# A change to a kernel

A Trainium2 kernel in Tile. Each change is traced through the code before it is run; then its result is given, and at the end why.

## The inputs

From the reference program:

~~~python
D_MODEL = 1024
BATCH = 1
SEQ = 256
DEPTH = 2
N_A = (DEPTH + 1) // 2
N_B = DEPTH // 2
HEAD_DIM = 64
A_GROUPS = 3
A_HEADS_PER_GROUP = 5
A_HEADS = A_GROUPS * A_HEADS_PER_GROUP
A_WIDTH = A_HEADS * HEAD_DIM
DILATED_PATTERNS = ((128, 1), (512, 4), (2048, 16))
QUERY_BLOCK = 128
ROT_DIM = HEAD_DIM // 4
ROPE_THETA = 500000.0
NEG_INF = -1e30
CHUNK = 128
GMLP_HALF = 2 * D_MODEL
GMLP_GROUPS = 8
N_EXPERT_GROUPS = 4
EXPERTS_PER_GROUP = 4
N_EXPERTS = N_EXPERT_GROUPS * EXPERTS_PER_GROUP
TOP_K_INNER = 2
D_EXPERT = 256
EPS = 1e-6
kernel_name = "hybrid_dilated_attn_gmlp_hmoe_encoder"
_drawn_inputs = setup_inputs
def setup_inputs(seed: int = 0) -> dict:
    key = jax.random.key(seed)
    ks = jax.random.split(key, 24)
    f32 = jnp.float32
    def nrm(k, shape, fan_in, s=1.0):
        return jax.random.normal(k, shape, f32) * (s * fan_in ** -0.5)
    def gain(k, shape):
        return 1.0 + 0.02 * jax.random.normal(k, shape, f32)
    D = D_MODEL
    return {
        "x": jax.random.normal(ks[0], (BATCH, SEQ, D), f32),
        "c": jax.random.normal(ks[1], (BATCH, D), f32),
        "norm_mix": gain(ks[2], (DEPTH, D)),
        "norm_ffn": gain(ks[3], (DEPTH, D)),
        "w_ada": nrm(ks[4], (DEPTH, D, 6 * D), D, 0.5),
        "b_ada": 0.01 * jax.random.normal(ks[5], (DEPTH, 6 * D), f32),
        "a_w_qkv": nrm(ks[6], (N_A, D, 3 * A_WIDTH), D),
        "a_w_o": nrm(ks[7], (N_A, A_WIDTH, D), A_WIDTH),
        "b_w_in": nrm(ks[8], (N_B, D, 2 * GMLP_HALF), D),
        "b_v_gain": gain(ks[9], (N_B, GMLP_HALF)),
        "b_w_s": nrm(ks[10], (N_B, GMLP_GROUPS, CHUNK, CHUNK), CHUNK),
        "b_b_s": 1.0 + 0.01 * jax.random.normal(ks[11], (N_B, GMLP_GROUPS, CHUNK), f32),
        "b_w_o": nrm(ks[12], (N_B, GMLP_HALF, D), GMLP_HALF),
        "r_w_group": nrm(ks[13], (DEPTH, D, N_EXPERT_GROUPS), D),
        "r_b_group": 0.01 * jax.random.normal(ks[14], (DEPTH, N_EXPERT_GROUPS), f32),
        "r_w_expert": nrm(ks[15], (DEPTH, N_EXPERT_GROUPS, D, EXPERTS_PER_GROUP), D),
        "r_b_expert": 0.01 * jax.random.normal(ks[16], (DEPTH, N_EXPERT_GROUPS, EXPERTS_PER_GROUP), f32),
        "e_w_gate": nrm(ks[17], (DEPTH, N_EXPERTS, D, D_EXPERT), D),
        "e_w_up": nrm(ks[18], (DEPTH, N_EXPERTS, D, D_EXPERT), D),
        "e_w_down": nrm(ks[19], (DEPTH, N_EXPERTS, D_EXPERT, D), D_EXPERT),
        "final_norm": gain(ks[20], (D,)),
    }
def setup_inputs(seed=0):
    import zlib
    import numpy as np
    out = dict(_drawn_inputs(seed))
    spreads = {}
    factors = {'norm_mix': 4.728,
     'norm_ffn': 3.771,
     'b_ada': 2.864,
     'b_v_gain': 8.0,
     'b_b_s': 8.0,
     'r_b_group': 5.013,
     'r_b_expert': 8.0,
     'final_norm': 2.951}
    for name, (base, spread) in spreads.items():
        noise = np.random.default_rng([zlib.crc32(name.encode()), seed]).standard_normal(out[name].shape)
        drawn = base * np.exp(spread * noise) if base else spread * noise
        out[name] = __import__('jax').numpy.asarray(drawn.astype(out[name].dtype))
    for name, factor in factors.items():
        out[name] = (out[name] * factor).astype(out[name].dtype)
    return out
~~~

## The kernel

This version passes the check below. Parts that the changes do not touch are left out, as marked.

~~~python
from contextlib import ExitStack
import concourse.bass as bass
import concourse.tile as tile
from concourse import mybir
from concourse._compat import with_exitstack
F32 = mybir.dt.float32
F32R = mybir.dt.float32r
BF16 = mybir.dt.bfloat16
I32 = mybir.dt.int32
U32 = mybir.dt.uint32
AF = mybir.ActivationFunctionType
OP = mybir.AluOpType
AX = mybir.AxisListType
PSUM = bass.MemoryType.PSUM
P = 128
D = 1024
T = 256
DC = D // P
NB = T // P
NH = 15
HD = 64
NE = 16
CAP = 64
NEG = -1e30
EPS = 1e-6
POS = (0, 2, 1)
W8, W4, K1 = 16, 8, 10
C_ID, C_TRI, C_IOTA, C_I4, C_COS, C_SIN, C_FOLD, C_N = 0, 128, 256, 320, 324, 340, 356, 388
K_B, K_NORM, K_VG, K_N = 0, 96, 128, 144
@with_exitstack
def encoder(ctx: ExitStack, tc: tile.TileContext, a: dict, out: bass.AP, dbg=None):
    nc = tc.nc
    ctx.enter_context(tc.manual_schedule())
    const = ctx.enter_context(tc.tile_pool(name="const", bufs=1))
    w8 = ctx.enter_context(tc.tile_pool(name="w8", bufs=W8))
    w4 = ctx.enter_context(tc.tile_pool(name="w4", bufs=W4))
    k1 = ctx.enter_context(tc.tile_pool(name="k1", bufs=K1))
    sm = ctx.enter_context(tc.tile_pool(name="sm", bufs=3))
    ps = ctx.enter_context(tc.tile_pool(name="ps", bufs=1, space=PSUM))
    def big(name, shape=(P, 2048), dt=F32):
        return w8.tile(list(shape), dt, name=name, tag="w8")
    def mid(name, shape=(P, D), dt=F32):
        return w4.tile(list(shape), dt, name=name, tag="w4")
    def small(name, shape=(P, T), dt=F32):
        return k1.tile(list(shape), dt, name=name, tag="k1")
    def warm(n):
        p = bank("warm")
        for _ in range(n):
            mm(p, zeros[:, 0:P], zeros, start=True, stop=True)
    def load(name, src, shape=(P, 2048)):
        t = big(name, shape)
        nc.sync.dma_start(t, src)
        return t
    def bank(name, shape=(P, 512)):
        return ps.tile(list(shape), F32, name=name, tag="b", bufs=4)
    def bank2(name, shape=(P, 1024)):
        return ps.tile(list(shape), F32, name=name, tag="s", bufs=2)
    mm = nc.tensor.matmul
    V, S, G = nc.vector, nc.scalar, nc.gpsimd
    def rows(src, n):
        return bass.AP(tensor=src.tensor, offset=src.offset, ap=[[0, P], [1, n]])
    X = [const.tile([P, D], F32, name=f"X{b}") for b in range(NB)]
    cact = const.tile([P, D], F32, name="cact")
    cst = const.tile([P, C_N], F32, name="cst")
# ... lines 65 to 68 left out
    cols = const.tile([P, K_N], F32, name="cols")
    nc.scalar.dma_start(cols, a["cols"])
    bp1 = const.tile([P, 96], F32, name="bp1")
    wr = const.tile([P, 2, DC, 32], F32, name="wr")
    rb = const.tile([P, 40], F32, name="rb")
    ident = cst[:, C_ID:C_ID + P]
    iota = cst[:, C_IOTA:C_IOTA + CAP]
    iota4 = cst[:, C_I4:C_I4 + 4]
    junk = const.tile([P, D], BF16, name="junk")
    nhalf = const.tile([P, 1], F32, name="nhalf")
    G.memset(nhalf, -0.5)
    tri = const.tile([P, P], BF16, name="tri")
    G.tensor_copy(tri, cst[:, C_TRI:C_TRI + P])
    ones = const.tile([P, P], BF16, name="ones")
    G.memset(ones, 1.0)
    zeros = const.tile([P, 512], BF16, name="zeros")
    G.memset(zeros, 0.0)
    LG = const.tile([P, NB, 8], F32, name="LG")
    G.memset(LG, NEG)
    LS = const.tile([P, NB, 8], F32, name="LS")
    G.memset(LS, NEG)
    modc = [const.tile([P, 48], F32, name=f"modc{l}") for l in range(2)]
    GS = {}
    ada_next = [0]
    gt = {}
    def ada_cols(l, i):
        if i < 8:
            return (i, 8 + i)
        if i < 12:
            return (16 + 2 * (i - 8), 17 + 2 * (i - 8))
        if i < 20:
            return (24 + i - 12, 32 + i - 12)
        return (40 + 2 * (i - 20), 41 + 2 * (i - 20))
    def gains(l, f, j0, j1):
        if (l, f) not in GS:
            GS[l, f] = (const.tile([P, DC], F32, name=f"G{l}{f}"), const.tile([P, DC], F32, name=f"B{l}{f}"))
        g, b = GS[l, f]
        sh, sc = (24, 32) if f else (0, 8)
        kb = K_B + 48 * l
        kn = K_NORM + 16 * l + 8 * f
        for j in [slice(j0, j1)]:
            o = lambda base: slice(base + j0, base + j1)
            V.tensor_tensor(g[:, j], modc[l][:, o(sc)], bp1[:, o(48 * l + sc)], op=OP.add)
            V.tensor_tensor(g[:, j], g[:, j], cols[:, o(kn)], op=OP.mult)
            V.tensor_tensor(b[:, j], modc[l][:, o(sh)], cols[:, o(kb + sh)], op=OP.add)
    def row_gate(l, f):
        c0 = 40 if f else 16
        col = sm.tile([P, DC], F32, name="gcol")
        V.tensor_tensor(col, modc[l][:, c0:c0 + 8], cols[:, K_B + 48 * l + c0:K_B + 48 * l + c0 + 8], op=OP.add)
        g = const.tile([P, D], F32, name=f"gt{l}{f}", tag="gt", bufs=2)
        for h in range(2):
            p = bank("pgt", (P, 4, P))
            for j in range(4):
                nc.tensor.transpose(p[:, j, :], col[:, 4 * h + j:4 * h + j + 1].to_broadcast([P, P]), ident)
            S.activation(g[:, h * 512:(h + 1) * 512], p.rearrange("p a b -> p (a b)"), AF.Copy)
        gt[l, f] = g
    def ada(n):
        for _ in range(n):
            if ada_next[0] >= 48:
                return
            l, i = divmod(ada_next[0], 24)
            ada_next[0] += 1
            ada_tile(l, i, load("wada", a["w_ada"][l, i]))
            if i == 7 and l > 0:
                gains(l, 0, 0, 8)
            elif i == 19:
                gains(l, 1, 0, 8)
    def ada_tile(l, i, w):
        for h, c in enumerate(ada_cols(l, i)):
            V.scalar_tensor_tensor(junk, w[:, h * D:(h + 1) * D], 1.0, cact, op0=OP.mult, op1=OP.mult,
                                   accum_out=modc[l][:, c:c + 1])
    def rstd_of(src, b):
        ss = sm.tile([P, 2], F32, name="ss")
        S.activation(junk, src, AF.Square, scale=1.0 / 32.0, accum_out=ss[:, 0:1])
        V.tensor_scalar_add(ss[:, 1:2], ss[:, 0:1], EPS)
        r = sm.tile([P, 1], F32, name="rstd")
        G.tensor_tensor(r, ss[:, 1:2], nhalf, op=OP.pow)
        return r
    def transpose_rows(xn, b, evac):
        for h in range(2):
            p = bank("ptr", (P, 4, P))
            for j in range(4):
                nc.tensor.transpose(p[:, j, :], xn[:, (4 * h + j) * P:(4 * h + j + 1) * P], ident)
            evac(b, h, p)
    def split(w, n, eng, m=P):
        hi, lo = mid("whi", dt=F32R), mid("wlo", dt=F32R)
        S.activation(hi[:m, :n], w, AF.Copy)
        eng.tensor_tensor(lo[:m, :n], w, hi[:m, :n].bitcast(F32), op=OP.subtract)
        return hi, lo
    def residual(y, g, b):
        t = mid("rt")
        for n in range(2):
            sl = slice(n * 512, (n + 1) * 512)
            V.tensor_tensor(t[:, sl], y[:, sl], g[:, sl], op=OP.mult)
            (V if n else G).tensor_tensor(X[b][:, sl], X[b][:, sl], t[:, sl], op=OP.add)
    RT = {}
    def router_prep(l):
        g, bb = GS[l, 1]
        wg = const.tile([P, DC, 32], F32, name="wg", tag="wg", bufs=1)
        V.tensor_tensor(wg, wr[:, l], g[:, :, None].to_broadcast([P, DC, 32]), op=OP.mult)
        p = bank("plb", (P, 20))
        for k in range(DC):
            mm(p, bb[:, k:k + 1].to_broadcast([P, P]), wr[:, l, k, 0:20], start=(k == 0), stop=(k == 7))
        lb = sm.tile([P, 20], F32, name="lb", bufs=1)
        V.tensor_tensor(lb, p, rb[:, 20 * l:20 * l + 20], op=OP.add)
        RT[l] = (wg, lb)
    def three(x, w):
        return ((x[0], w[0]), (x[0], w[1]), (x[1], w[0]))
    def attention():
# ... lines 178 to 183 left out
        def evac(b, h, p):
            o = xnT[:, 4 * h:4 * h + 4, b * P:(b + 1) * P]
            if h:
                V.tensor_copy(o, p)
            else:
                S.activation(o, p, AF.Copy)
# ... lines 190 to 195 left out
        def acc(b, n):
            return pq[b, n][:, :480] if n < 2 else pk[b][:, (n - 2) * 512:(n - 2) * 512 + 480]
        def project(o, j, w):
            for b in range(NB):
                for i, (x_, w_) in enumerate(three(hx, w)):
                    for n in range(2):
                        mm(o(b, n), x_[:, j, b * P:(b + 1) * P], w_[:, n * 480:(n + 1) * 480],
                           start=(j == 0 and i == 0), stop=(j == 7 and i == 2))
# ... lines 204 to 219 left out
        QK = [big("QK", (P, 30, HD)) for b in range(NB)]
# ... lines 221 to 229 left out
        VV = big("VV", (P, NB, 960))
        QT = [big("QT", (P, 8, T)) for _ in range(2)]
        def rope(b):
            r1, r2 = QK[b][:, :, 0:8], QK[b][:, :, 8:16]
            cos = cst[:, None, C_COS + 8 * b:C_COS + 8 * b + 8].to_broadcast([P, 30, 8])
            sin = cst[:, None, C_SIN + 8 * b:C_SIN + 8 * b + 8].to_broadcast([P, 30, 8])
            t = mid("rope", (P, 4, 30, 8))
            V.tensor_tensor(t[:, 0], r1, cos, op=OP.mult)
            V.tensor_tensor(t[:, 1], r2, sin, op=OP.mult)
            V.tensor_tensor(t[:, 2], r2, cos, op=OP.mult)
            V.tensor_tensor(t[:, 3], r1, sin, op=OP.mult)
            V.tensor_tensor(r1, t[:, 0], t[:, 1], op=OP.subtract)
            V.tensor_tensor(r2, t[:, 2], t[:, 3], op=OP.add)
        def turn_qk(b, u):
            p = bank2("pT", (P, 8, P))
            for c in range(8):
                w = P if c < 7 else HD
                src = QK[b].rearrange("p h d -> p (h d)")[:, u * 960 + c * P:u * 960 + c * P + w]
                nc.tensor.transpose(p[:w, c, :], src, ident)
            sl = slice(b * P, (b + 1) * P)
            S.activation(QT[u][:, 0:7, sl], p[:, 0:7, :], AF.Copy)
            V.tensor_copy(QT[u][:HD, 7, sl], p[:HD, 7, :])
# ... lines 252 to 275 left out
        def score(s):
            h, qb = divmod(s, 2)
            p = bank2("pS")
            for g in range(3):
                i = 3 * h + g
                r = slice((i % 2) * HD, (i % 2) * HD + HD)
                mm(p[:, POS[g] * T:(POS[g] + 1) * T], QT[0][r, i // 2, qb * P:(qb + 1) * P], QT[1][r, i // 2, :],
                   start=True, stop=True)
            return p
        def soften(s, p):
            e = mid("prob", (P, 768))
            mn = sm.tile([P, 1], F32, name="mn")
            V.tensor_tensor_reduce(e, p[:, :768], mask[:, s % 2, :], -0.125, -NEG, OP.add, OP.min, mn)
            tot[s] = sm.tile([P, 1], F32, name="tot")
            S.activation(e, e, AF.Exp, bias=mn, scale=-1.0, accum_out=tot[s])
            prob[s] = e
        def normalise(s):
            ri = sm.tile([P, 1], F32, name="ri")
            V.reciprocal(ri, tot.pop(s))
            V.tensor_scalar_mul(prob[s], prob[s], ri)
        def turn(s):
            h, qb = divmod(s, 2)
            if qb == 0:
                PT[h] = big("PT", (P, 6, T))
            e = prob.pop(s)
            for u in range(2):
                p = bank("pP", (P, 3, P))
                for c in range(3):
                    k = (3 * u + c) * P
                    nc.tensor.transpose(p[:, c, :], e[:, k:k + P], ident)
                S.activation(PT[h][:, 3 * u:3 * u + 3, qb * P:(qb + 1) * P], p, AF.Copy)
# ... lines 307 to 321 left out
        def load_wo(i):
            if i < 3:
                wo[i] = load("wo", a["w_o"][2 * i * P:(2 * i + 2) * P, :].rearrange("(k p) d -> p k d", p=P), (P, 2, D))
            else:
                wo[i] = big("wo", (P, 2, D))
                nc.sync.dma_start(wo[i][:, 0, :], a["w_o"][6 * P:7 * P, :])
                nc.sync.dma_start(wo[i][:HD, 1, :], a["w_o"][7 * P:7 * P + HD, :])
        def split_wo(c):
            m = P if c < 7 else HD
            return split(wo[c // 2][:m, c % 2, :], D, G, m)
# ... lines 332 to 362 left out
        for b in range(NB):
            for c in (6, 7):
                proj_out(y, b, ox, ws[c], c, P if c < 7 else HD, False, c == 7)
            residual(y[b], gt[0, 0], b)
    def proj_out(y, b, x, w, c, m, first, last):
        for i, (x_, w_) in enumerate(three(x, w)):
            for n in range(2):
                mm(y[b][:, n * 512:(n + 1) * 512], x_[:m, c, b * P:(b + 1) * P], w_[:m, n * 512:(n + 1) * 512],
                   start=(first and i == 0), stop=(last and i == 2))
    def gating():
        g, bb = GS[1, 0]
        hx = (big("hhi", (P, DC, T), F32R), big("hlo", (P, DC, T), F32R))
        rs = [rstd_of(X[b], b) for b in range(NB)]
        xn = [mid("xn") for b in range(NB)]
        for b in range(NB):
            V.tensor_scalar_mul(xn[b], X[b], rs[b])
        def evac(b, h, p):
            t = mid("hk", (P, 4, P))
            for j in range(4):
                k = 4 * h + j
                if j % 2:
                    S.activation(t[:, j, :], p[:, j, :], AF.Identity, bias=bb[:, k:k + 1], scale=g[:, k:k + 1])
                else:
                    V.tensor_scalar(t[:, j, :], p[:, j, :], g[:, k:k + 1], bb[:, k:k + 1],
                                    op0=OP.mult, op1=OP.add)
            o = hx[0][:, 4 * h:4 * h + 4, b * P:(b + 1) * P]
            S.activation(o, t, AF.Copy)
            V.tensor_tensor(hx[1][:, 4 * h:4 * h + 4, b * P:(b + 1) * P], t, o.bitcast(F32), op=OP.subtract)
        for b in range(NB):
            transpose_rows(xn[b], b, evac)
        win, ws = {}, {}
        def fetch(i):
            if i < 32:
                t = i // 2
                if i % 2 == 0:
                    win[t] = load("win", a["w_in"][t])
                ws[i] = split(win[t][:, (i % 2) * D:(i % 2 + 1) * D], D, G)
                if i % 2:
                    del win[t]
        wo, wos = {}, {}
        def fetch_o(c):
            if c < 16:
                if c % 2 == 0:
                    wo[c // 2] = load("bwo", a["b_wo"][c // 2], (P, 2, D))
                wos[c] = split(wo[c // 2][:, c % 2, :], D, G)
        vv = [big("vv") for b in range(NB)]
        st = [sm.tile([P, 4, 6], F32, name="bst") for b in range(NB)]
        fetch(0)
        fetch(1)
        for n in range(4):
            pv = [bank("pvv") for b in range(NB)]
            for q in range(4):
                i = 4 * n + q
                fetch(i + 2)
                w = ws.pop(i)
                for b in range(NB):
                    for k in range(2):
                        kc = 2 * q + k
                        for u, (x_, w_) in enumerate(three(hx, w)):
                            mm(pv[b], x_[:, kc, b * P:(b + 1) * P], w_[:, k * 512:(k + 1) * 512],
                               start=(kc == 0 and u == 0), stop=(kc == 7 and u == 2))
            for b in range(NB):
                S.activation(vv[b][:, n * 512:(n + 1) * 512], pv[b], AF.Gelu)
                V.bn_stats(st[b][:, n, :], vv[b][:, n * 512:(n + 1) * 512])
            ada(2)
        for b in range(NB):
            mv = sm.tile([P, 2], F32, name="bmv")
            V.bn_aggr(mv, st[b].rearrange("p a b -> p (a b)"))
            r = sm.tile([P, 2], F32, name="lrs")
            V.tensor_scalar_add(r[:, 0:1], mv[:, 1:2], EPS)
            G.tensor_tensor(r[:, 1:2], r[:, 0:1], nhalf, op=OP.pow)
            V.tensor_scalar(vv[b], vv[b], mv[:, 0:1], r[:, 1:2], op0=OP.subtract, op1=OP.mult)
        wb = big("wb", (P, 2, 8, P))
        wsb, bsb = wb[:, 0], wb[:, 1]
        nc.sync.dma_start(wsb, a["w_s"])
        nc.sync.dma_start(bsb, rows(a["b_s"], D))
        gx = ([big("ghi", (P, 8, T), F32R) for _ in range(2)], [big("glo", (P, 8, T), F32R) for _ in range(2)])
        uT = {}
        def gate_chunk(c):
            p = bank("pvs", (P, T))
            for b in range(NB):
                mm(p[:, b * P:(b + 1) * P], vv[b][:, c * P:(c + 1) * P], wsb[:, c // 2, :], start=True, stop=True)
            t = small("gch", (P, NB, P))
            V.scalar_tensor_tensor(t, p.rearrange("p (b q) -> p b q", b=NB), cols[:, K_VG + c:K_VG + c + 1],
                                   bsb[:, c // 2:c // 2 + 1, :].to_broadcast([P, NB, P]), op0=OP.mult, op1=OP.add)
            tf = t.rearrange("p b q -> p (b q)")
            V.tensor_tensor(tf, tf, uT[c // 4][:, c % 4, :], op=OP.mult)
            hi = gx[0][c // 8][:, c % 8, :]
            S.activation(hi, tf, AF.Copy)
            V.tensor_tensor(gx[1][c // 8][:, c % 8, :], tf, hi.bitcast(F32), op=OP.subtract)
        for n in range(4):
            pu = [bank("pu", (P, 2, T)) for _ in range(2)]
            for q in range(4):
                i = 16 + 4 * n + q
# ... lines 457 to 460 left out
                for k in range(2):
                    kc = 2 * q + k
                    for f in range(4):
                        for u, (x_, w_) in enumerate(three(hx, w)):
                            mm(pu[f // 2][:, f % 2, :], w_[:, k * 512 + f * P:k * 512 + (f + 1) * P], x_[:, kc, :],
                               start=(kc == 0 and u == 0 and f % 2 == 0), stop=(kc == 7 and u == 2),
                               skip_group_check=True)
                if n > 0:
                    gate_chunk(4 * (n - 1) + q)
            uT[n] = mid("uT", (P, 4, T))
            for u in range(2):
                S.activation(uT[n][:, 2 * u:2 * u + 2, :], pu[u], AF.Gelu)
            ada(1)
        y = [bank2("y") for b in range(NB)]
        for c in range(16):
# ... lines 476 to 478 left out
            if 2 <= c < 5:
                gate_chunk(11 + c)
            xg = (gx[0][c // 8], gx[1][c // 8])
            for b in range(NB):
                if c < 14:
# ... lines 484 to 494 left out
    def experts(l):
        g, bb = GS[l, 1]
# ... lines 497 to 518 left out
        L = sm.tile([P, NB, 16], F32, name="L", bufs=1)
        for b in range(NB):
            mm(pt[:, b, :], lt[:, b * P:(b + 1) * P], cst[:, C_FOLD:C_FOLD + 32], start=True, stop=True)
        for b in range(NB):
            V.scalar_tensor_tensor(LG[:, b, 0:4], pt[:, b, 0:4], rs[b], lb[:, 0:4], op0=OP.mult, op1=OP.add)
        for b in range(NB):
            V.scalar_tensor_tensor(L[:, b, :], pt[:, b, 4:20], rs[b], lb[:, 4:20], op0=OP.mult, op1=OP.add)
        xnf = big("xnf", (P, NB, D))
        xhi = big("xhi", (P, NB, D), F32R)
        xlo = big("xlo", (P, NB, D), F32R)
        for b in range(NB):
            S.activation(xnf[:, b, :], X[b], AF.Copy, scale=rs[b])
            S.activation(xhi[:, b, :], X[b], AF.Copy, scale=rs[b])
            G.tensor_tensor(xlo[:, b, :], xnf[:, b, :], xhi[:, b, :].bitcast(F32), op=OP.subtract)
        m8 = sm.tile([P, 2, NB, 8], F32, name="m8", bufs=1)
        i8 = sm.tile([P, 2, NB, 8], U32, name="i8", bufs=1)
        for b in range(NB):
            V.max(m8[:, 0, b, :], LG[:, b, :])
        for b in range(NB):
            V.max_index(i8[:, 0, b, :], m8[:, 0, b, :], LG[:, b, :])
        fi = sm.tile([P, 3, NB], F32, name="fi", bufs=1)
        V.tensor_copy(fi[:, 0, :], i8[:, 0, :, 0])
        ohg = sm.tile([P, NB, 4], F32, name="ohg", bufs=1)
        i4 = iota4[:, None, :].to_broadcast([P, NB, 4])
        V.tensor_tensor(ohg, i4, fi[:, 0, :, None].to_broadcast([P, NB, 4]), op=OP.is_equal)
        tmp = sm.tile([P, NB, 4, 4], F32, name="tmp", bufs=1)
        for b in range(NB):
            V.tensor_tensor(tmp[:, b], L[:, b, :].rearrange("p (g e) -> p e g", e=4),
                            ohg[:, b, None, :].to_broadcast([P, 4, 4]), op=OP.mult)
        V.tensor_reduce(LS[:, :, 0:4], tmp, axis=AX.X, op=OP.add)
        for b in range(NB):
            V.max(m8[:, 1, b, :], LS[:, b, :])
        for b in range(NB):
            V.max_index(i8[:, 1, b, :], m8[:, 1, b, :], LS[:, b, :])
        V.tensor_copy(fi[:, 1:3, :], i8[:, 1, :, 0:2].rearrange("p b k -> p k b"))
        oh = sm.tile([P, 2, NB, 4], F32, name="oh", bufs=1)
        for k in range(2):
            V.tensor_tensor(oh[:, k], i4, fi[:, 1 + k, :, None].to_broadcast([P, NB, 4]), op=OP.is_equal)
        ain = sm.tile([P, NB, 4], F32, name="ain", bufs=1)
        V.tensor_tensor(ain, oh[:, 0], oh[:, 1], op=OP.add)
        a16 = sm.tile([P, NB, 4, 4], BF16, name="a16", bufs=1)
        for b in range(NB):
            V.tensor_tensor(a16[:, b], ohg[:, b, :, None].to_broadcast([P, 4, 4]),
                            ain[:, b, None, :].to_broadcast([P, 4, 4]), op=OP.mult)
        af = a16.rearrange("p b g e -> p b (g e)")
        pr = bank("pr", (P, NB, NE))
        mm(pr[:, 0, :], tri, af[:, 0, :], start=True, stop=True)
        mm(pr[:, 1, :], ones, af[:, 0, :], start=True, stop=False)
        mm(pr[:, 1, :], tri, af[:, 1, :], start=False, stop=True)
        rk = sm.tile([P, NB, NE], F32, name="rk", bufs=1)
        V.tensor_tensor(rk, pr, af, op=OP.mult)
        sel = big("sel", (P, NB, NE, CAP), F32R)
        for h in range(2):
            for b in range(NB):
                es = slice(8 * h, 8 * h + 8)
                V.tensor_tensor(sel[:, b, es, :], iota[:, None, :].to_broadcast([P, 8, CAP]),
                                rk[:, b, es, None].to_broadcast([P, 8, CAP]), op=OP.is_equal)
        z = sm.tile([P, NB, 5], F32, name="z", bufs=1)
        V.tensor_tensor(z[:, :, 0:4], LG[:, :, 0:4], m8[:, 0, :, 0:1].to_broadcast([P, NB, 4]), op=OP.subtract)
        V.tensor_tensor(z[:, :, 4:5], m8[:, 1, :, 1:2], m8[:, 1, :, 0:1], op=OP.subtract)
        S.activation(z, z, AF.Exp)
        dn = sm.tile([P, 2, NB], F32, name="dn", bufs=1)
        V.tensor_reduce(dn[:, 0, :], z[:, :, 0:4], axis=AX.X, op=OP.add)
        V.tensor_scalar_add(dn[:, 1, :], z[:, :, 4], 1.0)
        V.reciprocal(dn, dn)
        V.tensor_tensor(dn[:, 0, :], dn[:, 0, :], dn[:, 1, :], op=OP.mult)
        V.tensor_tensor(dn[:, 1, :], dn[:, 0, :], z[:, :, 4], op=OP.mult)
        for k in range(2):
            V.tensor_tensor(oh[:, k], oh[:, k], dn[:, k, :, None].to_broadcast([P, NB, 4]), op=OP.mult)
        V.tensor_tensor(oh[:, 0], oh[:, 0], oh[:, 1], op=OP.add)
        gate = sm.tile([P, NB, 4, 4], F32, name="gate", bufs=1)
        for b in range(NB):
            V.tensor_tensor(gate[:, b], ohg[:, b, :, None].to_broadcast([P, 4, 4]),
                            oh[:, 0, b, None, :].to_broadcast([P, 4, 4]), op=OP.mult)
        gf = gate.rearrange("p b g e -> p b (g e)")
        sg = big("sg", (P, NB, NE, CAP))
        for h in range(4):
            for b in range(NB):
                es = slice(4 * h, 4 * h + 4)
                G.tensor_tensor(sg[:, b, es, :], sel[:, b, es, :].bitcast(F32),
                                gf[:, b, es, None].to_broadcast([P, 4, CAP]), op=OP.mult)
        pc = bank("pc", (P, NE))
        for b in range(NB):
            mm(pc, ones, af[:, b, :], start=(b == 0), stop=(b == 1))
        mc = sm.tile([P, 2, 8], F32, name="mc", bufs=1)
        V.tensor_reduce(mc[:, 0, :], pc.rearrange("p (q e) -> p q e", e=2), axis=AX.X, op=OP.max)
        nx = sm.tile([P, 8], I32, name="nx", bufs=1)
        V.tensor_scalar(mc[:, 1, :], mc[:, 0, :], CAP + 0.5, None, op0=OP.is_gt)
        V.scalar_tensor_tensor(mc[:, 1, :], mc[:, 0, :], 2 * CAP + 0.5, mc[:, 1, :], op0=OP.is_gt, op1=OP.add)
        V.scalar_tensor_tensor(nx, mc[:, 0, :], 3 * CAP + 0.5, mc[:, 1, :], op0=OP.is_gt, op1=OP.add)
        self_ = sel.rearrange("p b e c -> p b (e c)")
        sgf = sg.rearrange("p b e c -> p b (e c)")
        xeT, wts, pgu = {}, {}, {}
        def gather(q, part=None):
            if not part:
                xeT[q] = big("xeT", (P, DC, T))
            for h in range(4) if part is None else (2 * part, 2 * part + 1):
                p = bank("pg", (P, 2, T))
                for u in range(2):
                    d = 2 * h + u
                    for b in range(NB):
                        for xi, x_ in enumerate((xhi, xlo)):
                            mm(p[:, u, :], x_[:, b, d * P:(d + 1) * P], self_[:, b, q * T:(q + 1) * T],
                               start=(b == 0 and xi == 0), stop=(b == 1 and xi == 1), skip_group_check=True)
                for u in range(2):
                    d = 2 * h + u
                    if u:
                        S.activation(xeT[q][:, d, :], p[:, u, :], AF.Identity, bias=bb[:, d:d + 1],
                                     scale=g[:, d:d + 1])
                    else:
                        V.tensor_scalar(xeT[q][:, d, :], p[:, u, :], g[:, d:d + 1], bb[:, d:d + 1],
                                        op0=OP.mult, op1=OP.add)
        def weights(p, part):
            if part == 0:
                wts[p] = {}
                for k2 in range(2):
                    for e in range(2):
                        wts[p][e, k2] = load("wgu", a["e_gu"][l, 2 * p + e, k2])
            else:
                for e in range(2):
                    wts[p][e] = load("wdn", a["e_dn"][l, 2 * p + e], (P, 2, D))
        def gate_up(p, o, x, c0, k0, k1):
            for k in range(k0, k1):
                for e in range(2):
                    mm(o[e * CAP:(e + 1) * CAP, :], x[:, k, c0 + e * CAP:c0 + (e + 1) * CAP],
                       wts[p][e, k // 4][:, (k % 4) * 512:(k % 4 + 1) * 512], start=(k == 0), stop=(k == 7),
                       skip_group_check=True)
        def slots(src):
            t = bank("pst", (P, T))
            for b in range(NB):
                nc.tensor.transpose(t[:, b * P:(b + 1) * P], src(b), ident)
            gs_ = sm.tile([P, 1], F32, name="gs", bufs=4)
            S.activation(junk[:, :T], t, AF.Copy, accum_out=gs_)
            st = small("ST", dt=F32R)
            V.tensor_scalar(st, t, 0.0, None, op0=OP.is_gt)
            return gs_, st
        def activate(o, gs_):
            s = small("silu")
            S.activation(s, o[:, 0:T], AF.Silu)
            V.scalar_tensor_tensor(s, o[:, T:2 * T], gs_, s, op0=OP.mult, op1=OP.mult)
            return s
        def turn(s):
            t = bank("pat", (P, 2, P))
            for f in range(2):
                nc.tensor.transpose(t[:, f, :], s[:, f * P:(f + 1) * P], ident)
            o = small("atT", (P, 2, P))
            V.tensor_copy(o, t)
            return o
        def down(p, at):
            hi, lo = mid("yhi", dt=F32R), mid("ylo", dt=F32R)
            for n in range(2):
                t = bank("pd")
                for f in range(2):
                    for e in range(2):
                        mm(t[e * CAP:(e + 1) * CAP, :], at[:, f, e * CAP:(e + 1) * CAP],
                           wts[p][e][:, f, n * 512:(n + 1) * 512], start=(f == 0), stop=(f == 1),
                           skip_group_check=True)
                sl = slice(n * 512, (n + 1) * 512)
                S.activation(hi[:, sl], t, AF.Copy)
                V.tensor_tensor(lo[:, sl], t, hi[:, sl].bitcast(F32), op=OP.subtract)
            return hi, lo
        y = [bank2("y") for b in range(NB)]
        def scatter(st, Y, first, last):
            for b in range(NB):
                for xi in range(2):
                    for n in range(2):
                        mm(y[b][:, n * 512:(n + 1) * 512], st[:, b * P:(b + 1) * P],
                           Y[xi][:, n * 512:(n + 1) * 512], start=(first and xi == 0),
                           stop=(last and xi == 1), skip_group_check=True)
        def extra(p):
            v = nc.values_load(nx[0:1, p:p + 1], min_val=0, max_val=3)
            with tc.If(v > 0):
                rx = sm.tile([P, NB, 2], F32, name="rx", bufs=1)
                V.tensor_copy(rx, rk[:, :, 2 * p:2 * p + 2])
                with tc.For_i(0, v, 1):
                    V.tensor_scalar_add(rx, rx, -float(CAP))
                    sx = small("sx", (P, NB, 2, CAP), F32R)
                    gx = small("gx", (P, NB, 2, CAP))
                    for b in range(NB):
                        V.tensor_tensor(sx[:, b], iota[:, None, :].to_broadcast([P, 2, CAP]),
                                        rx[:, b, :, None].to_broadcast([P, 2, CAP]), op=OP.is_equal)
                        V.tensor_tensor(gx[:, b], sx[:, b].bitcast(F32),
                                        gf[:, b, 2 * p:2 * p + 2, None].to_broadcast([P, 2, CAP]), op=OP.mult)
                    sxf = sx.rearrange("p b e c -> p b (e c)")
                    gxf = gx.rearrange("p b e c -> p b (e c)")
                    xe = mid("xe", (P, DC, P))
                    for d in range(DC):
                        t = bank("pgx", (P, P))
                        for b in range(NB):
                            for xi, x_ in enumerate((xhi, xlo)):
                                mm(t, x_[:, b, d * P:(d + 1) * P], sxf[:, b, :], start=(b == 0 and xi == 0),
                                   stop=(b == 1 and xi == 1))
                        V.tensor_scalar(xe[:, d, :], t, g[:, d:d + 1], bb[:, d:d + 1], op0=OP.mult, op1=OP.add)
                    gs_, st = slots(lambda b: gxf[:, b, :])
                    o = bank("pgux")
                    gate_up(p, o, xe, 0, 0, 8)
                    scatter(st, down(p, turn(activate(o, gs_))), False, False)
        gather(0)
        nxt = slots(lambda b: sgf[:, b, 0:P])
        for b in range(NB):
            for n in range(2):
                mm(y[b][:, n * 512:(n + 1) * 512], zeros[:, 0:P], zeros, start=True, stop=False,
                   skip_group_check=True)
        prev = None
        weights(0, 0)
        for p in range(8):
            gs_, st = nxt
            weights(p, 1)
            pgu[p] = bank("pgu")
            gate_up(p, pgu[p], xeT[p // 2], (p % 2) * P, 0, 8)
            act = activate(pgu[p], gs_)
            if p + 1 < 8:
                nxt = slots(lambda b: sgf[:, b, (p + 1) * P:(p + 2) * P])
            if p < 6:
                gather(p // 2 + 1, p % 2)
            at = turn(act)
            if prev:
                scatter(*prev, False, False)
            prev = (st, down(p, at))
            if p < 7:
                weights(p + 1, 0)
            extra(p)
            if p == 5:
                row_gate(l, 1)
        scatter(*prev, False, True)
        for b in range(NB):
            residual(y[b], gt[l, 1], b)
    attention()
    if dbg: dbg("X_attn", X)
    experts(0)
# ... lines 749 to 753 left out
    fn = const.tile([P, D], F32, name="fn", tag="gt", bufs=2)
    nc.scalar.dma_start(fn, rows(a["final_norm"], D))
    for b in range(NB):
        r = rstd_of(X[b], b)
        o = big("o", (P, D))
        V.scalar_tensor_tensor(o, X[b], r, fn, op0=OP.mult, op1=OP.mult)
        nc.sync.dma_start(out[b * P:(b + 1) * P, :], o)
def _layout(np, i):
    f = lambda n: np.asarray(i[n])
    ada = f("w_ada").transpose(0, 2, 1).reshape(2, 6, DC, P, D)
    tiles = []
    for s in (0, 3):
        tiles.append(np.stack([ada[:, s], ada[:, s + 1]], axis=3))
        tiles.append(ada[:, s + 2].reshape(2, 4, 2, P, D).transpose(0, 1, 3, 2, 4))
    w_ada = np.concatenate(tiles, axis=1).reshape(2, 24, P, 2 * D)
    perm = [g * 5 + h for h in range(5) for g in range(3)]
    qkv = f("a_w_qkv")[0].reshape(D, 3, NH, HD)[:, :, perm, :].reshape(DC, P, 3, NH * HD)
    w_qk = qkv[:, :, 0:2].reshape(DC, P, 2 * NH * HD)
    w_v = qkv[:, :, 2].reshape(4, 2, P, NH * HD).transpose(0, 2, 1, 3)
    w_o = f("a_w_o")[0].reshape(NH, HD, D)[perm].reshape(NH * HD, D)
# ... lines 774 to 776 left out
    b_wo = f("b_w_o")[0].reshape(8, 2, P, D).transpose(0, 2, 1, 3)
    gu = np.stack([f("e_w_gate"), f("e_w_up")], axis=3).reshape(2, NE, 2, 4, P, 512)
    e_gu = gu.transpose(0, 1, 2, 4, 3, 5).reshape(2, NE, 2, P, 2048)
    e_dn = f("e_w_down").reshape(2, NE, 2, P, D).transpose(0, 1, 3, 2, 4).reshape(2, NE, P, 2048)
    w_r = np.zeros((P, 2, DC, 32), np.float32)
    w_r[..., 0:4] = f("r_w_group").reshape(2, DC, P, 4).transpose(2, 0, 1, 3)
    w_r[..., 4:20] = f("r_w_expert").transpose(0, 2, 1, 3).reshape(2, DC, P, 16).transpose(2, 0, 1, 3)
    rb = np.concatenate([f("r_b_group"), f("r_b_expert").reshape(2, 16)], axis=1).reshape(1, 40)
    col = lambda v, n: v.reshape(n, P).T
    cols = np.concatenate([col(f("b_ada").reshape(-1), 96)]
                          + [col(f(n)[l], DC) for l in range(2) for n in ("norm_mix", "norm_ffn")]
# ... lines 788 to 807 left out
def kernel(**inputs):
    import numpy as np
    import concourse.bacc as bacc
    from concourse.bass_utils import run_bass_kernel_spmd
    arrays = _layout(np, inputs)
    nc = bacc.Bacc("TRN2", target_bir_lowering=False, num_devices=1)
    a = {n: nc.dram_tensor(n, v.shape, F32, kind="ExternalInput").ap() for n, v in arrays.items()}
    out = nc.dram_tensor("out", (T, D), F32, kind="ExternalOutput").ap()
    with tile.TileContext(nc) as tc:
        encoder(tc, a, out)
    r = run_bass_kernel_spmd(nc, [arrays], core_ids=[0])
    return r.results[0]["out"].reshape(1, T, D)
~~~

## The check

Each version is built for the chip and then run in the instruction-level simulator with its race detector on. The run must end, and the outputs must be finite and agree with the reference within bounds. A version can fail by a data race, a semaphore race, a deadlock, NaN or inf, wrong values, a read of memory that it has not written, or a refusal by the build. The simulator fills memory that was never written with NaN and refuses most reads of bytes that still belong to an earlier tile. Tile gives a tile its slot at its first write; tiles of one tag take their slots in the order in which the code first writes them, while other ready work may be reordered; a deadlock over slots is found when the kernel is built.

## Change 1, to the kernel above

~~~diff
--- before.py
+++ after.py
@@ -20,11 +20,12 @@
 NH = 15
 HD = 64
 NE = 16
-CAP = 64
+CAP = 32
+SL = 2 * CAP
 NEG = -1e30
 EPS = 1e-6
 POS = (0, 2, 1)
-W8, W4, K1 = 16, 8, 10
+W8, W4, K1 = 17, 7, 5
 C_ID, C_TRI, C_IOTA, C_I4, C_COS, C_SIN, C_FOLD, C_N = 0, 128, 256, 320, 324, 340, 356, 388
 K_B, K_NORM, K_VG, K_N = 0, 96, 128, 144
 @with_exitstack
@@ -83,6 +84,11 @@
     G.memset(ones, 1.0)
     zeros = const.tile([P, 512], BF16, name="zeros")
     G.memset(zeros, 0.0)
+    sg = [const.tile([P, NB, 2, SL], F32, name=f"sg{i}") for i in range(3)]
+    for t in sg:
+        G.memset(t, 0.0)
+    sx = const.tile([P, NB, 2, SL], F32R, name="sx")
+    G.memset(sx.bitcast(F32), 0.0)
     LG = const.tile([P, NB, 8], F32, name="LG")
     G.memset(LG, NEG)
     LS = const.tile([P, NB, 8], F32, name="LS")
@@ -406,6 +412,7 @@
                     wo[c // 2] = load("bwo", a["b_wo"][c // 2], (P, 2, D))
                 wos[c] = split(wo[c // 2][:, c % 2, :], D, G)
         vv = [big("vv") for b in range(NB)]
+        gx = ([big("ghi", (P, 8, T), F32R) for _ in range(2)], [big("glo", (P, 8, T), F32R) for _ in range(2)])
         st = [sm.tile([P, 4, 6], F32, name="bst") for b in range(NB)]
         fetch(0)
         fetch(1)
@@ -436,7 +443,6 @@
         wsb, bsb = wb[:, 0], wb[:, 1]
         nc.sync.dma_start(wsb, a["w_s"])
         nc.sync.dma_start(bsb, rows(a["b_s"], D))
-        gx = ([big("ghi", (P, 8, T), F32R) for _ in range(2)], [big("glo", (P, 8, T), F32R) for _ in range(2)])
         uT = {}
         def gate_chunk(c):
             p = bank("pvs", (P, T))
@@ -562,12 +568,11 @@
                             ain[:, b, None, :].to_broadcast([P, 4, 4]), op=OP.mult)
         af = a16.rearrange("p b g e -> p b (g e)")
         pr = bank("pr", (P, NB, NE))
-        mm(pr[:, 0, :], tri, af[:, 0, :], start=True, stop=True)
-        mm(pr[:, 1, :], ones, af[:, 0, :], start=True, stop=False)
-        mm(pr[:, 1, :], tri, af[:, 1, :], start=False, stop=True)
+        for b in range(NB):
+            mm(pr[:, b, :], tri, af[:, b, :], start=True, stop=True)
         rk = sm.tile([P, NB, NE], F32, name="rk", bufs=1)
         V.tensor_tensor(rk, pr, af, op=OP.mult)
-        sel = big("sel", (P, NB, NE, CAP), F32R)
+        sel = mid("sel", (P, NB, NE, CAP), F32R)
         for h in range(2):
             for b in range(NB):
                 es = slice(8 * h, 8 * h + 8)
@@ -591,43 +596,39 @@
             V.tensor_tensor(gate[:, b], ohg[:, b, :, None].to_broadcast([P, 4, 4]),
                             oh[:, 0, b, None, :].to_broadcast([P, 4, 4]), op=OP.mult)
         gf = gate.rearrange("p b g e -> p b (g e)")
-        sg = big("sg", (P, NB, NE, CAP))
-        for h in range(4):
+        def weigh(p):
+            t = sg[p % 3]
+            es = slice(2 * p, 2 * p + 2)
             for b in range(NB):
-                es = slice(4 * h, 4 * h + 4)
-                G.tensor_tensor(sg[:, b, es, :], sel[:, b, es, :].bitcast(F32),
-                                gf[:, b, es, None].to_broadcast([P, 4, CAP]), op=OP.mult)
-        pc = bank("pc", (P, NE))
-        for b in range(NB):
-            mm(pc, ones, af[:, b, :], start=(b == 0), stop=(b == 1))
+                G.tensor_tensor(t[:, b, :, b * CAP:(b + 1) * CAP], sel[:, b, es, :].bitcast(F32),
+                                gf[:, b, es, None].to_broadcast([P, 2, CAP]), op=OP.mult)
+            return t
+        pc = bank("pc", (P, NB, NE))
+        mm(pc, ones, af, start=True, stop=True)
+        mb = sm.tile([P, NB, 8], F32, name="mb", bufs=1)
+        V.tensor_reduce(mb, pc.rearrange("p b (q e) -> p b q e", e=2), axis=AX.X, op=OP.max)
         mc = sm.tile([P, 2, 8], F32, name="mc", bufs=1)
-        V.tensor_reduce(mc[:, 0, :], pc.rearrange("p (q e) -> p q e", e=2), axis=AX.X, op=OP.max)
+        V.tensor_tensor(mc[:, 0, :], mb[:, 0, :], mb[:, 1, :], op=OP.max)
         nx = sm.tile([P, 8], I32, name="nx", bufs=1)
         V.tensor_scalar(mc[:, 1, :], mc[:, 0, :], CAP + 0.5, None, op0=OP.is_gt)
         V.scalar_tensor_tensor(mc[:, 1, :], mc[:, 0, :], 2 * CAP + 0.5, mc[:, 1, :], op0=OP.is_gt, op1=OP.add)
         V.scalar_tensor_tensor(nx, mc[:, 0, :], 3 * CAP + 0.5, mc[:, 1, :], op0=OP.is_gt, op1=OP.add)
-        self_ = sel.rearrange("p b e c -> p b (e c)")
-        sgf = sg.rearrange("p b e c -> p b (e c)")
         xeT, wts, pgu = {}, {}, {}
-        def gather(q, part=None):
-            if not part:
-                xeT[q] = big("xeT", (P, DC, T))
-            for h in range(4) if part is None else (2 * part, 2 * part + 1):
-                p = bank("pg", (P, 2, T))
-                for u in range(2):
-                    d = 2 * h + u
-                    for b in range(NB):
-                        for xi, x_ in enumerate((xhi, xlo)):
-                            mm(p[:, u, :], x_[:, b, d * P:(d + 1) * P], self_[:, b, q * T:(q + 1) * T],
-                               start=(b == 0 and xi == 0), stop=(b == 1 and xi == 1), skip_group_check=True)
-                for u in range(2):
-                    d = 2 * h + u
-                    if u:
-                        S.activation(xeT[q][:, d, :], p[:, u, :], AF.Identity, bias=bb[:, d:d + 1],
-                                     scale=g[:, d:d + 1])
-                    else:
-                        V.tensor_scalar(xeT[q][:, d, :], p[:, u, :], g[:, d:d + 1], bb[:, d:d + 1],
-                                        op0=OP.mult, op1=OP.add)
+        def gather(o, d0, d1):
+            for d in range(d0, d1):
+                if d % 4 == 0:
+                    xeT[o, d // 4] = big("xeT", (P, 4, 8, SL))
+                p = bank("pg", (P, 8, SL))
+                for b in range(NB):
+                    for xi, x_ in enumerate((xhi, xlo)):
+                        mm(p[:, :, b * CAP:(b + 1) * CAP], x_[:, b, d * P:(d + 1) * P],
+                           sel[:, b, 8 * o:8 * o + 8, :], start=(b == 0 and xi == 0), stop=(xi == 1),
+                           skip_group_check=True)
+                t = xeT[o, d // 4][:, d % 4]
+                if d % 2:
+                    S.activation(t, p, AF.Identity, bias=bb[:, d:d + 1], scale=g[:, d:d + 1])
+                else:
+                    V.tensor_scalar(t, p, g[:, d:d + 1], bb[:, d:d + 1], op0=OP.mult, op1=OP.add)
         def weights(p, part):
             if part == 0:
                 wts[p] = {}
@@ -637,16 +638,15 @@
             else:
                 for e in range(2):
                     wts[p][e] = load("wdn", a["e_dn"][l, 2 * p + e], (P, 2, D))
-        def gate_up(p, o, x, c0, k0, k1):
-            for k in range(k0, k1):
+        def gate_up(p, o, x):
+            for k in range(DC):
                 for e in range(2):
-                    mm(o[e * CAP:(e + 1) * CAP, :], x[:, k, c0 + e * CAP:c0 + (e + 1) * CAP],
-                       wts[p][e, k // 4][:, (k % 4) * 512:(k % 4 + 1) * 512], start=(k == 0), stop=(k == 7),
-                       skip_group_check=True)
+                    mm(o[e * SL:(e + 1) * SL, :], x(k, e), wts[p][e, k // 4][:, (k % 4) * 512:(k % 4 + 1) * 512],
+                       start=(k == 0), stop=(k == 7), skip_group_check=True)
         def slots(src):
             t = bank("pst", (P, T))
             for b in range(NB):
-                nc.tensor.transpose(t[:, b * P:(b + 1) * P], src(b), ident)
+                nc.tensor.transpose(t[:, b * P:(b + 1) * P], src[:, b].rearrange("p e c -> p (e c)"), ident)
             gs_ = sm.tile([P, 1], F32, name="gs", bufs=4)
             S.activation(junk[:, :T], t, AF.Copy, accum_out=gs_)
             st = small("ST", dt=F32R)
@@ -670,7 +670,7 @@
                 t = bank("pd")
                 for f in range(2):
                     for e in range(2):
-                        mm(t[e * CAP:(e + 1) * CAP, :], at[:, f, e * CAP:(e + 1) * CAP],
+                        mm(t[e * SL:(e + 1) * SL, :], at[:, f, e * SL:(e + 1) * SL],
                            wts[p][e][:, f, n * 512:(n + 1) * 512], start=(f == 0), stop=(f == 1),
                            skip_group_check=True)
                 sl = slice(n * 512, (n + 1) * 512)
@@ -692,54 +692,72 @@
                 V.tensor_copy(rx, rk[:, :, 2 * p:2 * p + 2])
                 with tc.For_i(0, v, 1):
                     V.tensor_scalar_add(rx, rx, -float(CAP))
-                    sx = small("sx", (P, NB, 2, CAP), F32R)
-                    gx = small("gx", (P, NB, 2, CAP))
+                    gx = small("gx", (P, NB, 2, SL))
                     for b in range(NB):
-                        V.tensor_tensor(sx[:, b], iota[:, None, :].to_broadcast([P, 2, CAP]),
+                        V.tensor_tensor(sx[:, b, :, b * CAP:(b + 1) * CAP], iota[:, None, :].to_broadcast([P, 2, CAP]),
                                         rx[:, b, :, None].to_broadcast([P, 2, CAP]), op=OP.is_equal)
+                    for b in range(NB):
                         V.tensor_tensor(gx[:, b], sx[:, b].bitcast(F32),
-                                        gf[:, b, 2 * p:2 * p + 2, None].to_broadcast([P, 2, CAP]), op=OP.mult)
+                                        gf[:, b, 2 * p:2 * p + 2, None].to_broadcast([P, 2, SL]), op=OP.mult)
                     sxf = sx.rearrange("p b e c -> p b (e c)")
-                    gxf = gx.rearrange("p b e c -> p b (e c)")
-                    xe = mid("xe", (P, DC, P))
-                    for d in range(DC):
-                        t = bank("pgx", (P, P))
+                    xr = mid("xr")
+                    for n in range(2):
+                        t = bank("pgx")
                         for b in range(NB):
                             for xi, x_ in enumerate((xhi, xlo)):
-                                mm(t, x_[:, b, d * P:(d + 1) * P], sxf[:, b, :], start=(b == 0 and xi == 0),
+                                mm(t, sxf[:, b, :], x_[:, b, n * 512:(n + 1) * 512], start=(b == 0 and xi == 0),
                                    stop=(b == 1 and xi == 1))
-                        V.tensor_scalar(xe[:, d, :], t, g[:, d:d + 1], bb[:, d:d + 1], op0=OP.mult, op1=OP.add)
-                    gs_, st = slots(lambda b: gxf[:, b, :])
+                        if n:
+                            V.tensor_copy(xr[:, n * 512:(n + 1) * 512], t)
+                        else:
+                            S.activation(xr[:, n * 512:(n + 1) * 512], t, AF.Copy)
+                    xe = mid("xe", (P, DC, P))
+                    for h in range(2):
+                        t = bank("pxe", (P, 4, P))
+                        for j in range(4):
+                            nc.tensor.transpose(t[:, j, :], xr[:, (4 * h + j) * P:(4 * h + j + 1) * P], ident)
+                        for j in range(4):
+                            d = 4 * h + j
+                            if j % 2:
+                                S.activation(xe[:, d, :], t[:, j, :], AF.Identity, bias=bb[:, d:d + 1],
+                                             scale=g[:, d:d + 1])
+                            else:
+                                V.tensor_scalar(xe[:, d, :], t[:, j, :], g[:, d:d + 1], bb[:, d:d + 1],
+                                                op0=OP.mult, op1=OP.add)
+                    gs_, st = slots(gx)
                     o = bank("pgux")
-                    gate_up(p, o, xe, 0, 0, 8)
+                    gate_up(p, o, lambda k, e: xe[:, k, e * SL:(e + 1) * SL])
                     scatter(st, down(p, turn(activate(o, gs_))), False, False)
-        gather(0)
-        nxt = slots(lambda b: sgf[:, b, 0:P])
+        weights(0, 0)
+        gather(0, 0, 8)
+        nxt = slots(weigh(0))
+        sgn = weigh(1)
         for b in range(NB):
             for n in range(2):
                 mm(y[b][:, n * 512:(n + 1) * 512], zeros[:, 0:P], zeros, start=True, stop=False,
                    skip_group_check=True)
         prev = None
-        weights(0, 0)
         for p in range(8):
             gs_, st = nxt
+            pgu[p] = bank("pgu")
+            gate_up(p, pgu[p], lambda k, e: xeT[p // 4, k // 4][:, k % 4, 2 * (p % 4) + e, :])
             weights(p, 1)
-            pgu[p] = bank("pgu")
-            gate_up(p, pgu[p], xeT[p // 2], (p % 2) * P, 0, 8)
+            if p < 7:
+                weights(p + 1, 0)
+            extra(p)
             act = activate(pgu[p], gs_)
             if p + 1 < 8:
-                nxt = slots(lambda b: sgf[:, b, (p + 1) * P:(p + 2) * P])
-            if p < 6:
-                gather(p // 2 + 1, p % 2)
+                nxt = slots(sgn)
+                if p + 2 < 8:
+                    sgn = weigh(p + 2)
+            if p < 4:
+                gather(1, 2 * p, 2 * p + 2)
+            if p == 5:
+                row_gate(l, 1)
             at = turn(act)
             if prev:
                 scatter(*prev, False, False)
             prev = (st, down(p, at))
-            if p < 7:
-                weights(p + 1, 0)
-            extra(p)
-            if p == 5:
-                row_gate(l, 1)
         scatter(*prev, False, True)
         for b in range(NB):
             residual(y[b], gt[l, 1], b)
~~~

### Trace

1. Hunks in order.
- `CAP` 64→32, `SL`=64; pools w8 17, w4 7, k1 5; `iota` is 32 wide.
- New const `sg[0..2]` and `sx` (F32R), 1024 B each, zeroed by GpSimd.
- The `tile()` calls of gating's `gx` move up.
- `pr` ranks per block; `sel` (4096 B) moves to w4.
- `weigh` replaces the big `sg`; `pc` becomes (P,2,16); new `mb`.
- `gather` uses one bank per d with strided outputs; `xeT` is 8192 B.
- `gate_up`, `down` index by `SL`.
- `extra`: new `xr` (w4), bank `pxe`, const `sx`.
- Main loop reordered; `extra(p)` comes before `activate`.

2. Does SBUF fit? Bytes per partition, each tile padded to 32.
- Pools: 17×8192 + 7×4096 + 5×1024 = 173056.
- Printed const: X 8192, cact 4096, cst 1568, cols 576, bp1 384, wr 2048, rb 160, junk 2048, nhalf 32, tri and ones 512, zeros 1024, LG and LS 128, modc 384, gains 256, gt 8192, wg 1024 = 30624. With `sg` and `sx`: 34720.
- Printed sm tags: nine small tags (eight at 3×32, `lb` 96) = 864, bst 288, L, m8, i8, tmp, rk, gate, gs 896, oh, a16, z, mb, mc 320, fi, ohg, ain, dn, nx, rx 192 = 2560.
- Total 210336. The Trainium skill, "SBUF — State Buffer", gives about 208 KiB usable, so about 2,500 B remain.
- Net growth is 3136 B. The pools of `mask` and `lt` are in left-out lines. The printed tiles fit.

3. Ranks and counts. `mm(pr[:, b, :], tri, af[:, b, :], start=True, stop=True)`: the second start clears bits, not data, and nothing accumulates afterwards, so both blocks survive. `rk` now runs up to 128 within a block. `pc` has 32 columns. `mb` takes the maximum over each pair and `mc[:, 0]` over both blocks. A count of 128 exceeds 96.5 and gives `nx`=3: ranks 1–32 in the main pass, three extra trips up to 128. That matches `max_val=3`. The values of `iota` and `tri` lie in the left-out part of `_layout`; only the slice width changes.

4. `gather`. `pg` is 8×64 fp32 = 2048 B, one bank. For d=0, b=0, xi=0 starts and writes columns e×64+0..31. Then xi=1 adds there. For b=1, xi=0 has `start=False` and writes e×64+32..63. Does it add onto stale data? The Trainium skill, "PSUM — Partial Sum Buffer", states that a first matmul clears the bits of the whole bank on the quadrants written, and that a strided output sets only the columns it addresses. So b=1 overwrites, then adds. All 512 columns are written before the evacuation reads `p`. Both operands are F32R; the moving side is 256 contiguous elements.
`xeT[0,0]` holds d 0–3 and `xeT[0,1]` d 4–7. `gather(1, 2p, 2p+2)` for p=0..3 covers d 0..7, with tiles created at d=0 and d=4. The first read of `xeT[1,*]` is at p=4, expert index 2×0+e, after the last write at p=3. At p=7 the index is 6+e ≤ 7.

5. `weigh` and `slots`. `weigh(p)` writes `t[:, b, :, b*32:(b+1)*32]`. The other half is read by the transpose; who wrote it? `G.memset(t, 0.0)`, and no later write touches it in either layer. The transpose puts slot e×64+b×32+c on partitions, the same order as `xeT`'s 64 columns per expert and `o[e*SL:(e+1)*SL]`, which starts at partitions 0 and 64. Rotation: `weigh(0)`→sg0, `weigh(1)`→sg1, p=0 writes sg2, p=1 writes sg0, whose transposes came before the loop. p=5 writes `weigh(7)`→sg1 after `slots` at p=3 read pair 4 from it. Tile tracks these write-after-read pairs.

6. `extra(p)` at its new place. It needs `wts[p][e, k2]` and `wts[p][e]`; `weights(p, 1)` stands three lines above. `y` was started by the zero matmuls before p=0. `sx[:, b, :, b*CAP:(b+1)*CAP]` is rewritten each trip and the other half holds the memset zeros, so the full-width read for `gx` is covered. `mm(t, sxf[:, b, :], x_[...512])` has a 128-column stationary operand and yields slots × 512. `xr` is filled in both halves. The transposes give (d, slot), and `g[:, d]` scales by partition as needed. ScalarE and VectorE alternate on bank `pxe`; Tile serialises same-bank pairs. Empty slots have `gs_`=0 and `st`=0.
One operand is new in kind: the zero half of `sx` is written as F32 through `sx.bitcast(F32)` and consumed by an F32R matmul. Zero has the same bits in both types, so the values hold. Whether the build accepts this writer, the Trainium skill does not say.

7. k1, five slots. At `extra(p)`: `ST(p-1)` and `ST(p)` are held. The body writes `gx`, `ST`, `silu`, making five. `atT` is the sixth; can it get a slot? `gx` was last read by the transposes in `slots(gx)`, earlier and independent of `atT`, so its slot is free. Outside: `ST(p-1)`, `ST(p)`, `silu`, `ST(p+1)`, `atT` make five. The next request comes after `scatter(*prev)` and `down`.

8. w4, seven slots. At `extra(p)`: `sel` (read until `weigh(7)`), `prev`'s `yhi` and `ylo`, then `xr`, `xe`, `yhi`, `ylo`: seven, with `xr` already dead by `down`. In gating's first loop, `fetch(i + 2)` keeps three pairs, six. In the second loop `uT[n-1]` is live too; three pairs would make seven, and `uT[n]` is written after the last `gate_chunk` of n−1. The fetch lines there and most of attention's w4 use are left out.

9. w8, 17 slots. At p=2: `xhi`, `xlo`, three `xeT`, four `wgu(2)`, two `wdn(2)`, four `wgu(3)` = 15. After `extra(2)` the `wgu(2)` tiles free before `xeT[1,1]` is written. At p=3, counting all four `xeT`, 16. `wdn(p-1)` frees after `down(p-1)`. The moved `gx` calls take no slot until `gate_chunk` writes them.

10. PSUM tag b, four slots. `pgu[p]` now stays live across `extra(p)`, which leaves three. In the body, `pgx`, `pxe`, `pst`, `pgux`, `pat` and `pd` are each read out by instructions that need no further bank. `pgu`'s group is finished and no other tile shares its bank. `row_gate` follows `activate`, after which `pgu` is free.

11. Weighing. No printed line gives a fault that is certain. Possible ones: a build refusal for space (about 2,500 B of margin on printed tiles) or for the F32 writer of `sx`; a slot deadlock in w4 within left-out lines. The riskiest new access is the b=1 half of `pg` written without a start, closed by `start=(b == 0 and xi == 0)` clearing the whole bank. Next are the unwritten halves of `sg` and `sx`, closed by the memsets. The forecast is a pass, with a build refusal as the main alternative.

Verdict before the run: it passes the check (chance of passing: 56 in 100).

### Result

The version deadlocked.

~~~text
DeadlockException: Deadlock detected!
Tile pgx_1571 (needed by I-1549, BassTileConditionalBlock from kernel.py::690) is waiting for a slot of tag 'b' of pool 'ps' (bufs=4); only 1 of that tag's slots is held (by pgu_1506), but this control-flow block can't start until as many are free as its body uses.
If the tiles on a line above must be live at the same time, raise bufs= for their tag or give some of them another tag.
  line 834, in kernel: with tile.TileContext(nc) as tc:
~~~

## Trying a fix

The message says that `pgx_1571` of tag `b` (4 slots) waits while `pgu_1506` holds one: the conditional block needs all the slots its body uses free at entry. The change put `extra(p)` between `gate_up(p, pgu[p], ...)` and `activate`, the only reader of `pgu`, so three are free. The body's nine bank tiles run one after another, yet three do not suffice; likely reused slots are not discounted. Counted so, k1 fails next: `gx`, `ST`, `silu`, `atT` plus held `ST(p-1)` and `ST(p)` make six against `K1` 5. The repair must enter the block without a bank and with six k1 slots. Placing it after `activate` would add `silu`; before `gate_up` does not. The sixth slot's 1024 B come from `sg`, where two tiles suffice: `weigh(p+2)` rewrites the one read a pass earlier.

~~~diff
--- before.py
+++ after.py
@@ -26,5 +26,5 @@
 EPS = 1e-6
 POS = (0, 2, 1)
-W8, W4, K1 = 17, 7, 5
+W8, W4, K1 = 17, 7, 6
 C_ID, C_TRI, C_IOTA, C_I4, C_COS, C_SIN, C_FOLD, C_N = 0, 128, 256, 320, 324, 340, 356, 388
 K_B, K_NORM, K_VG, K_N = 0, 96, 128, 144
@@ -85,5 +85,5 @@
     zeros = const.tile([P, 512], BF16, name="zeros")
     G.memset(zeros, 0.0)
-    sg = [const.tile([P, NB, 2, SL], F32, name=f"sg{i}") for i in range(3)]
+    sg = [const.tile([P, NB, 2, SL], F32, name=f"sg{i}") for i in range(2)]
     for t in sg:
         G.memset(t, 0.0)
@@ -598,5 +598,5 @@
         gf = gate.rearrange("p b g e -> p b (g e)")
         def weigh(p):
-            t = sg[p % 3]
+            t = sg[p % 2]
             es = slice(2 * p, 2 * p + 2)
             for b in range(NB):
@@ -740,10 +740,10 @@
         for p in range(8):
             gs_, st = nxt
-            pgu[p] = bank("pgu")
-            gate_up(p, pgu[p], lambda k, e: xeT[p // 4, k // 4][:, k % 4, 2 * (p % 4) + e, :])
             weights(p, 1)
             if p < 7:
                 weights(p + 1, 0)
             extra(p)
+            pgu[p] = bank("pgu")
+            gate_up(p, pgu[p], lambda k, e: xeT[p // 4, k // 4][:, k % 4, 2 * (p % 4) + e, :])
             act = activate(pgu[p], gs_)
             if p + 1 < 8:
~~~

At the block no bank is held, k1 holds two beside the body's four, and w4 holds `sel` and the previous `yhi` and `ylo` beside four: exactly seven. The w8 peak stays at 16 of 17, and SBUF use is unchanged. With two `sg` tiles each rewrite follows the transposes of the previous pass. Remaining risks are the full w4 tag, left-out users of the pools, and a value or build fault that the deadlock hid; a pass is more likely than not. Chance of passing: 77 in 100.

The patched version passed the check.

The pass confirms that `extra(p)` ahead of `gate_up` cures the deadlock; the patched version was not run on a chip. `K1` 6 and two `sg` tiles were not tested alone, so the k1 shortage that "fails next" remains unproven. "The repair must enter the block without a bank" is too strong: a body with at most three `b` tiles would also fit. It gives up issuing pair p's `gate_up` ahead of the block.

## Why change 1 failed

The rule, as the message puts it for this block and tag `b`, where the body uses only tiles that it creates: the control-flow block can't start until as many slots of the tag are free as its body uses. Before the change, `extra(p)` followed `activate` and `down`, so no `b` tile was live across it. The original body created 13 such tiles and passed, so the demand is likely capped at `bufs`. The cycle lies in Tile's slot allocation: the block waits for the slot of `pgu`, and `activate`, which would free it, first writes `silu`, a k1 tile whose first write comes after those of the body's k1 tiles.

On a chip. The build stops while the instructions are being ordered, so no program exists and nothing reaches a chip.

The trace in hindsight. Step 10 reached the place and closed it wrongly: "`pgu[p]` now stays live across `extra(p)`, which leaves three. In the body, ... are each read out by instructions that need no further bank." It assumed it to be enough that tiles inside `tc.If` take and return slots one by one, as in straight-line code, and did not note that the original order left all four free at `extra(p)`.

Step 7 rests on the same assumption when it gives `atT` the slot of `gx` inside the block; no run tested five k1 slots at a block that could start. Step 8's count of seven against seven holds for the printed lines, and the patched version passed with it.

Step 11 is false where it says that no printed line gives a certain fault: the deadlock follows from the printed place of `extra(p)`, in tag `b` and not in w4. Of its risks, the F32 memset of `sx` stands in the patched version too, so the build accepts it. The pools fit as well: the patched version uses as many bytes as the change did.

To carry over. When a `tc.If` or `tc.For_i` block is moved, or its body, the tiles live across it or a tag's `bufs` change, count for each pool tag the tiles live across the block and the tiles that the body creates. If a tile that the body does not use stays live across the block and the sum exceeds `bufs`, expect a slot deadlock at build, even where the body's tiles have short, disjoint lives.
